# A change to a kernel

A Trainium2 kernel in Tile. Each change is traced through the code before it is run; then its result is given, and at the end why.

## The inputs

From the reference program:

~~~python
D_MODEL = 1024
BATCH = 1
SEQ = 1024
DEPTH = 1
ML_WIDTH = D_MODEL
ML_HEADS = 4
ML_HEAD_DIM = ML_WIDTH // ML_HEADS
ML_CHUNK = 128
CONV_WIDTH = 5
DA_WIDTH = D_MODEL
DA_HEADS = 8
DA_V_DIM = DA_WIDTH // DA_HEADS
DA_QK_DIM = DA_V_DIM // 2
Q_BLOCK = 128
ROPE_THETA = 10000.0
NORM_EPS = 1e-6
SEG_SIZES = (ML_WIDTH,) * 5 + (4 * ML_HEADS,) + (DA_WIDTH,) * 4 + (D_MODEL,) * 2
PROJ_WIDTH = sum(SEG_SIZES)
kernel_name = "hybrid_mlstm_diffattn_gated_block"
_drawn_inputs = setup_inputs
def setup_inputs(seed: int = 0) -> dict:
    key = jax.random.key(seed)
    ks = jax.random.split(key, 14)
    f32 = jnp.float32
    x = jax.random.normal(ks[0], (BATCH, SEQ, D_MODEL), f32)
    positions = (jnp.arange(SEQ, dtype=jnp.int32)[None, :]
                 + jax.random.randint(ks[1], (BATCH, 1), 0, 1024, dtype=jnp.int32))
    norm_g = 1.0 + 0.02 * jax.random.normal(ks[2], (DEPTH, D_MODEL), f32)
    w_in = jax.random.normal(ks[3], (DEPTH, D_MODEL, PROJ_WIDTH), f32) * D_MODEL ** -0.5
    zeros_h = jnp.zeros((ML_HEADS,), f32)
    f_off = jnp.linspace(3.0, 6.0, ML_HEADS, dtype=f32)
    gate_offsets = jnp.stack([zeros_h, f_off, zeros_h, f_off])
    ml_gate_b = 0.1 * jax.random.normal(ks[4], (DEPTH, 4, ML_HEADS), f32) + gate_offsets[None]
    ml_conv_w = jax.random.normal(ks[5], (DEPTH, CONV_WIDTH, 2 * ML_WIDTH), f32) * CONV_WIDTH ** -0.5
    ml_norm_g = 1.0 + 0.02 * jax.random.normal(ks[6], (DEPTH, ML_HEADS, ML_HEAD_DIM), f32)
    da_lambda = 0.1 * jax.random.normal(ks[7], (DEPTH, 4, DA_QK_DIM), f32)
    da_subln_g = 1.0 + 0.02 * jax.random.normal(ks[8], (DEPTH, DA_V_DIM), f32)
    gate_b = 0.02 * jax.random.normal(ks[9], (DEPTH, 2, D_MODEL), f32)
    w_branch_a = jax.random.normal(ks[10], (DEPTH, ML_WIDTH, D_MODEL), f32) * ML_WIDTH ** -0.5
    w_branch_b = jax.random.normal(ks[11], (DEPTH, DA_WIDTH, D_MODEL), f32) * DA_WIDTH ** -0.5
    w_out = jax.random.normal(ks[12], (DEPTH, D_MODEL, D_MODEL), f32) * D_MODEL ** -0.5
    final_g = 1.0 + 0.02 * jax.random.normal(ks[13], (D_MODEL,), f32)
    return {"x": x, "positions": positions, "norm_g": norm_g, "w_in": w_in,
            "ml_gate_b": ml_gate_b, "ml_conv_w": ml_conv_w, "ml_norm_g": ml_norm_g,
            "da_lambda": da_lambda, "da_subln_g": da_subln_g, "gate_b": gate_b,
            "w_branch_a": w_branch_a, "w_branch_b": w_branch_b, "w_out": w_out,
            "final_g": final_g}
def setup_inputs(seed=0):
    import zlib
    import numpy as np
    out = dict(_drawn_inputs(seed))
    spreads = {}
    factors = {'norm_g': 4.497, 'ml_norm_g': 8.0, 'da_subln_g': 8.0, 'gate_b': 8.0, 'final_g': 2.741}
    for name, (base, spread) in spreads.items():
        noise = np.random.default_rng([zlib.crc32(name.encode()), seed]).standard_normal(out[name].shape)
        drawn = base * np.exp(spread * noise) if base else spread * noise
        out[name] = __import__('jax').numpy.asarray(drawn.astype(out[name].dtype))
    for name, factor in factors.items():
        out[name] = (out[name] * factor).astype(out[name].dtype)
    return out
~~~

## The kernel

This version passes the check below. Parts that the changes do not touch are left out, as marked.

~~~python
import numpy as np
import concourse.bass as bass
import concourse.tile as tile
from concourse import mybir
from concourse.masks import make_identity
F32 = mybir.dt.float32
F32R = mybir.dt.float32r
I32 = mybir.dt.int32
AF = mybir.ActivationFunctionType
ALU = mybir.AluOpType
AX = mybir.AxisListType
S = 1024
D = 1024
EPS = 1e-6
NH_A, DH = 4, 256
NH_B = 8
L = 256
# ... lines 18 to 47 left out
TP = 0.109
LAG = dict(Th=2.2, Sh=3.2, PVh=3.7, Mh=8.1, Fh=5.0, qk=14.0, T=6.8, PV=3.7, M=4.5, F=0.4, TTh=1.9, pj=1.6, TT=3.2, POh=1.6,
           PO=1.7, Wh=0.3, W=2.0, STh=2.1, ST=4.9, th=1.8, t=4.1, aq=9.0, outh=6.6, out=14.0, G=18.9)
class Unit:
    __slots__ = ("cost", "fn", "keys", "tag", "hold", "name", "after", "lane")
    def __init__(self, cost, fn, keys=(), tag=None, hold=0.0, name=None, after=(), lane=0):
        self.cost, self.fn, self.keys = cost, fn, keys
        self.tag, self.hold, self.name, self.after, self.lane = tag, hold, name, after, lane
# ... lines 56 to 77 left out
    def add(self, *units):
        for u in units:
            self.put(u)
    def weave(self, *lists):
        lanes = {}
        for i, un in enumerate(lists):
# ... lines 84 to 95 left out
class Block:
# ... lines 97 to 113 left out
    def rsqrt(self, pool, ssq, scale, bias, name, bufs=1):
# ... lines 115 to 127 left out
    def load_raw(self, key):
        if key in self.raws:
            return self.raws[key]
        raw = self.wpool.tile([128, 8, 128], F32, name="raw", tag="raw")
        if key[0] == "ag":
            self.q.dma_start(out=raw[:, :, 0:16], in_=self.A["w_ag"])
        elif key[0] in ("av", "bv"):
            self.q.dma_start(out=wide(raw), in_=self.A["w_" + key[0]][2 * key[1] + key[2]])
        else:
            self.q.dma_start(out=raw, in_=self.A["w_" + key[1]][key[2]])
        self.raws[key] = raw
        return raw
# ... lines 140 to 164 left out
            t = pool.tile([128, 8, 128], F32, name="raw", tag="raw", **({} if p % 2 == 0 else dict(bufs=2)))
# ... lines 166 to 203 left out
    def pair_units(self, p, sink):
        v, a = self.v, self.a
        B = lambda half, o: (self.hH[half][:, o:o + 4], self.hL[half][:, o:o + 4])
        T = lambda i: (self.TH[i], self.TL[i])
        plan = lambda: (B(0, 0), T(1), T(2), T(0), B(0, 4), B(1, 4), T(3))
        box = {}
        u = lambda n, bufs=1: self.s0.tile([128, 512], F32, name=n, tag=n, bufs=bufs)
        def product(f, k0):
            bH, bL = plan()[f]
            if k0 == 0:
                box["ps"] = self.bank("T")
            ps = box["ps"]
            wH, wL = self.wt[("sw", p, f)]
            for k in range(k0, k0 + 2):
                for m, (l, r) in enumerate(((wH, bH), (wH, bL), (wL, bH))):
# ... lines 219 to 222 left out
            if f == 0:
                box["p1"] = u("p1", 2)
                a.copy(box["p1"], ps)
            elif f == 1:
                box["u2"] = u("u2")
                add(box["u2"], box["p1"])
            elif f == 2:
                box["u3"] = u("u3")
                add(box["u3"], box["u2"])
            elif f == 3:
                sink(1, 1, ps, box["u3"])
                add(box["u2"], box["u2"])
            elif f == 4:
                sink(0, 0, ps, box["p1"])
            elif f == 5:
                sink(0, 1, ps, box["u2"])
            elif f == 6:
                sink(1, 0, ps, box["u3"])
        return [Unit(6 * MM, lambda f=f, k0=k0: product(f, k0), (("sw", p, f),)) for f in range(7) for k0 in (0, 2)]
    def big(self, n, dt=F32):
        return self.s0.tile([128, S + 4], dt, name=n, tag="big", bufs=6)
    def plain_sink(self, dst):
        box = {}
        def sink(i, j, ps, rest):
# ... lines 247 to 250 left out
            got.append(j)
# ... lines 252 to 254 left out
    def oz_sink(self, i0):
        v, a, box = self.v, self.a, {}
        def sink(i, j, ps, rest):
# ... lines 258 to 268 left out
            got.append(j)
# ... lines 270 to 273 left out
            self.q.dma_start(out=self.gd_ml[i0], in_=z)
        return sink
    def z_sink(self, h0):
        v, a, box = self.v, self.a, {}
        def sink(i, j, ps, rest):
# ... lines 279 to 287 left out
            got.append(j)
# ... lines 289 to 291 left out
    def conv_sink(self, seg, n):
        v, a, p, box = self.v, self.a, self.p, {}
        def sink(i, j, ps, rest):
# ... lines 295 to 300 left out
            got.append(j)
# ... lines 302 to 313 left out
    def run(self, units):
        order = []
        for u in units:
            for k in u.keys:
                if k not in order:
                    order.append(k)
        last = {}
        for i, u in enumerate(units):
            for k in u.keys:
                last[k] = i
        nxt = 0
        for i, u in enumerate(units):
            if u.keys:
                need = max(order.index(k) for k in u.keys) + 1
                room = lambda k: sum(1 if x[0] == "sw" else 2 for x in self.wt) + (1 if k[0] == "sw" else 2) <= 6
# ... lines 329 to 334 stand in the diff
                    del self.wt[k]
    PIECES = 8
    def proj(self, key, half, done, H=None, name=None):
        box = {}
        step = 24 // self.PIECES
        def piece(i):
            if i == 0:
                box["ps"] = self.psA.tile([128, 512], F32, name="pj", tag="pj", bufs=self.npj)
            ps, (wH, wL) = box["ps"], self.wt[key]
            rows = H or (lambda k: (self.hH[half][:, k, :], self.hL[half][:, k, :]))
            for n in range(i * step, (i + 1) * step):
                k, m = n // 3, n % 3
                rH, rL = rows(k)
                l, r = ((wH, rH), (wH, rL), (wL, rH))[m]
                self.t.matmul(ps, lhsT=l[:, k, :], rhs=r, start=(n == 0), stop=(n == 23))
            if i == self.PIECES - 1:
                done(ps)
        un = [Unit(MM * step, lambda i=i: piece(i), (key,)) for i in range(self.PIECES)]
# ... lines 353 to 362 left out
    def v_units(self, seg, n, done, after=()):
        box = {}
        def piece(s2, g):
            if g == 0:
                box["ps"] = self.psA.tile([128, 2, 256], F32, name="pj", tag="pj", bufs=self.npj)
# ... lines 368 to 372 left out
            for k in range(k0, k0 + 2):
                hH, hL = (x[s // 4][:, 4 * kh + k, c] for x in (self.hH, self.hL))
                for m, (l, r) in enumerate(((hH, wH), (hL, wH), (hH, wL))):
# ... lines 376 to 379 left out
        return sum((self.in_bank([Unit(6 * TP, lambda s2=s2, g=g: piece(s2, g), ((seg, n, (g // 2) % 2),), after=after)
# ... lines 381 to 403 left out
    def norm_gain(self):
        ps = self.bank("T")
# ... lines 406 to 408 left out
    def params(self):
        v, cp = self.v, self.const
        ps = self.bank("T")
# ... lines 412 to 420 left out
    def load_x(self, pool, half):
        if half == 0:
            self.xs = []
        for i in range(4 * half, 4 * half + 4):
            t = pool.tile([128, D], F32, name=f"x{i}", tag=f"x{i}")
            self.q.dma_start(out=t, in_=self.A["x"][0][i * 128:(i + 1) * 128, :])
            self.xs.append(t)
    def norm_x(self, pool, i):
        x = self.xs[i]
        ssq = pool.tile([128, 1], F32, name="ssqx", bufs=2)
        sq = pool.tile([128, D], F32, name="sq", tag="sq", bufs=2)
        self.a.activation(out=sq, in_=x, func=AF.Square, accum_out=ssq)
        rs = self.rsqrt(pool, ssq, 1.0 / D, EPS, f"rs{i}", bufs=2)
        self.v.tensor_scalar(out=x, in0=x, scalar1=rs[:, 0:1], scalar2=None, op0=ALU.mult)
    def transpose_block(self, i):
        if i == 0:
            pj = [self.psA.tile([128, 512], F32, name="pj", tag="pj", bufs=self.npj) for _ in range(2)]
            self.xps = pj + [self.bank("T") for _ in range(6)]
        for k in range(8):
            self.tr(self.xps[k][:, i * 128:(i + 1) * 128], self.xs[i][:, k * 128:(k + 1) * 128])
    def first_parts(self, pool, k):
        f = pool.tile([128, D], F32, name="f", tag=f"x{k}").rearrange("p (i s) -> p i s", i=2)
        self.f[k] = f
        for i in range(2):
            self.p.tensor_tensor(out=f[:, i], in0=self.hH[0][:, k + 4 * i].bitcast(F32), in1=self.hL[0][:, k + 4 * i].bitcast(F32),
                                 op=ALU.add)
    def sums(self, pool, k, half):
        v, p, fb = self.v, self.p, lambda x: x.bitcast(F32)
        f, ps, g = self.f[k], self.xps[k + 4 * half], self.g_in[:, k + 4 * half:k + 4 * half + 1]
        if half == 0:
            self.t12 = t = pool.tile([128, D], F32, name="t12", tag="sq", bufs=2)
            v.scalar_tensor_tensor(out=t[:, 0:512], in0=ps, scalar=g, in1=f[:, 0], op0=ALU.mult, op1=ALU.subtract)
            return
        t1, t2 = self.t12[:, 0:512], self.t12[:, 512:1024]
        v.scalar_tensor_tensor(out=t2, in0=ps, scalar=g, in1=t1, op0=ALU.mult, op1=ALU.subtract)
        p.tensor_tensor(out=f[:, 0], in0=t2, in1=f[:, 0], op=ALU.subtract)
        p.tensor_tensor(out=f[:, 1], in0=f[:, 1], in1=t2, op=ALU.subtract)
# ... lines 458 to 462 left out
        ps = self.bank("T")
# ... lines 464 to 473 left out
    def lam(self, pool):
# ... lines 475 to 482 left out
        self.nlam = self.const.tile([128, 1], F32, name="nlam")
        v.scalar_tensor_tensor(out=self.nlam, in0=v_e[:, 1:2], scalar=-LAMBDA_INIT, in1=v_e[:, 0:1],
                               op0=ALU.add, op1=ALU.subtract)
    def angles(self, pool):
# ... lines 487 to 489 left out
        ps = self.bank("T")
# ... lines 491 to 512 left out
        sn, cs = t3("sn"), t3("cs")
# ... lines 514 to 529 left out
        ps = self.bank("T")
# ... lines 531 to 533 left out
    def ml_gates(self):
# ... lines 535 to 537 left out
        def load():
            X["sm"] = pool.tile([128, S], F32, name="gsm", tag="sq", bufs=2)
            rows = [pool.tile([128, S], F32, name="grow", tag=f"x{6 + i}") for i in range(2)]
            X["slots"] = [rows[i // 4][0:64, (i % 4) * L:(i % 4) * L + L] for i in range(8)]
            X["used"] = 0
# ... lines 543 to 545 left out
        def products(half, part):
            if part == 0:
                X["ps"] = self.psA.tile([128, 512], F32, name="pj", tag="pj", bufs=self.npj)
# ... lines 549 to 551 left out
            for k in range(4 * part, 4 * part + 4):
                a_ = lambda: self.t.matmul(ps[0:48], lhsT=w[:, k, :], rhs=self.hH[half][:, k, :], start=(k == 0), stop=(k == 7))
                b_ = lambda: self.t.matmul(ps[0:16], lhsT=w[:, k, 0:16], rhs=self.hL[half][:, k, :], start=False, stop=False)
# ... lines 555 to 562 left out
        def rows():
            gd = self.dram.tile([16, S], F32, name="gd")
# ... lines 565 to 568 left out
            for d in range(2):
                r = slice(32 * d, 32 * d + 4 * NC)
                q.dma_start(out=ig[r], in_=gd[8 * d:8 * d + 4].rearrange("n (c t) -> (n c) t", t=L))
                q.dma_start(out=x[r], in_=gd[8 * d + 4:8 * d + 8].rearrange("n (c t) -> (n c) t", t=L))
# ... lines 573 to 579 left out
            v.tensor_tensor(out=u, in0=e, in1=u, op=ALU.subtract)
# ... lines 581 to 584 left out
            v.scalar_tensor_tensor(out=lf, in0=x, scalar=0.0, in1=u, op0=ALU.min, op1=ALU.subtract)
# ... lines 586 to 590 left out
            v.tensor_tensor(out=g, in0=ig, in1=b, op=ALU.subtract)
# ... lines 592 to 595 left out
            gg = self.dram.tile([2, 4 * NC, L], F32, name="gg")
# ... lines 597 to 600 left out
            for d in range(2):
                r = slice(32 * d, 32 * d + 32)
                c = L - 1 if d == 0 else 0
                v.tensor_copy(ends[r, 0:1], b[r, c:c + 1])
                v.tensor_copy(ends[r, 1:2], cm[r, c:c + 1])
        def chain():
            ends = X["ends"]
            ps = self.bank("T")
# ... lines 609 to 620 left out
        def weights():
            ig, x, nx, e, u, ln, iu, one = X["slots"]
            b, g, cm, ends = nx, ig, e, X["ends"]
            ps = self.bank("T")
# ... lines 625 to 639 left out
            X["out"] = dict(negM=M, sint=sint, emt=emt, ws=ws)
            X["dcb"] = dcb = small(128)
            v.tensor_copy(dcb, dec.broadcast_to([64, 128]))
        def columns():
            for nm, src in X["out"].items():
                ps = self.bank("T")
# ... lines 646 to 652 left out
            ps = self.bank("T")
# ... lines 654 to 656 left out
        mm = [Unit(8 * MM, lambda h=h, i=i: products(h, i), (("ag",),)) for h in range(2) for i in range(2)]
        mm[-1].name = "gates"
        return [Unit(0.0, load)], mm, [Unit(0.2, chain, name="chain", after=(("gates", 17.0),)),
                                       Unit(0.1, weights, name="weights", after=(("chain", 5.0),)),
                                       Unit(1.0, columns, after=(("weights", 5.0),))]
    def gate_units(self, seg, i):
# ... lines 663 to 668 left out
        return sum((self.proj(key, half, lambda ps, half=half: done(half, ps)) for half in range(2)), [])
    def da_rope(self, h, st):
        A, v, a, p, q = self.A, self.v, self.a, self.p, self.q
        w1 = self.w1
        fb = lambda x: x.bitcast(F32)
        def load(half):
            c = slice(half * 512, (half + 1) * 512)
# ... lines 676 to 708 stand in the diff
            q.dma_start(out=fb(st["k"][:, :, c]), in_=dr[2:4].rearrange("j c i s -> (c i) j s"))
# ... lines 710 to 716 stand in the diff
        def done(s2, ps):
            for i, st in enumerate(sts):
                if s2 == 0:
                    st["v"] = tuple(w1.tile([128, 8, 128], F32R, name=f"v{x}", tag=f"v{x}", bufs=3) for x in "HL")
                vH, vL = (x[:, 2 * s2:2 * s2 + 2, :] for x in st["v"])
                src = ps[:, :, 128 * i:128 * i + 128]
                a.copy(vH, src)
                v.tensor_tensor(out=vL, in0=src, in1=vH.bitcast(F32), op=ALU.subtract)
        return self.v_units("bv", n, done, ((("PV", 2 * n - 2, 3, 1), 0.0),))
    def ml_v(self, n):
        def done(s2, ps):
            t = self.wpool.tile([128, 512], F32, name="vt", tag="gt").rearrange("p (k e) -> p k e", k=2)
            self.a.copy(t, ps)
            self.q.dma_start(out=self.vd[n][:, 2 * s2:2 * s2 + 2, :], in_=t)
        return self.v_units("av", n, done)
    def da_parts(self, h, st):
        v, a, p, q, w1 = self.v, self.a, self.p, self.q, self.w1
        def scores(t, j):
            if t == 0 and j == 0:
                st["Z"] = w1.tile([128, 2, 8], F32, name="Z", tag="Z", bufs=2)
                st["ms"] = w1.tile([128, 8], F32, name="ms", tag="ms", bufs=2)
                st["att"] = w1.tile([128, S], F32, name="att", tag="att", bufs=1)
            qH, qL = st["q", t // 4]
            c = slice((t % 4) * 128, (t % 4) * 128 + 128)
            Z = st["Z"]
            ps = self.bank("S", (128, S))
            for x, first in ((qH, True), (qL, False)):
                for kh in range(2):
                    o = slice(kh * 512, (kh + 1) * 512)
                    self.t.matmul(ps[:, o], lhsT=x[:, j, c], rhs=st["k"][:, j, o], start=first, stop=not first)
            nm = w1.tile([128, 1], F32, name="nm", tag="nm", bufs=3)
# ... lines 748 to 761 stand in the diff
            if t % 2 == 0:
                st["pT", t // 2, g] = (w1.tile([128, 4, 256], F32R, name="pH", tag="pH", bufs=2),
                                       w1.tile([128, 4, 256], F32R, name="pL", tag="pL", bufs=2))
            pH, pL = st["pT", t // 2, g]
            ps = self.bank("T", (128, 4, 128))
# ... lines 767 to 773 stand in the diff
                st["pv"] = self.bank("PV")
            ps = st["pv"]
            pH, pL = st.pop(("pT", t2, g))
            for i in range(4):
                k = 4 * g + i
                for m, (l, r) in enumerate(((vH, pH), (vH, pL), (vL, pH))):
                    self.t.matmul(ps[:, 0:256], lhsT=l[:, k, :], rhs=r[:, i, :], start=(k == 0 and m == 0), stop=(k == 7 and m == 2))
            if g == 1:
                a.copy(st["att"][:, t2 * 256:(t2 + 1) * 256], ps[:, 0:256])
        def load_z():
            for half in range(2):
                st["g", half] = g = w1.tile([128, 512], F32, name="zg", tag="zg", bufs=2)
                q.dma_start(out=g, in_=self.zd[h][:, half * 512:(half + 1) * 512])
        def squares(t2):
            pt = self.bank("PV")
# ... lines 789 to 795 left out
            if t2 == 3:
                zz = w1.tile([128, 8], F32, name="zz", tag="zz", bufs=1)
                Z0 = st["Z"][:, 0, :]
                v.scalar_tensor_tensor(out=zz, in0=Z0, scalar=EPS, in1=Z0, op0=ALU.mult, op1=ALU.mult)
                rs = self.rsqrt(w1, st["ms"], 1.0 / 128.0, zz, "rb")
# ... lines 801 to 805 left out
        def finish():
            rs = st["rs"]
            ps = self.bank("PV")
            self.tr(ps[0:8, 0:128], rs)
            rb = w1.tile([128, 512], F32, name="rsb", tag="rsb", bufs=1)
            rows = rb[0:8, 0:128]
            a.copy(rows, ps[0:8, 0:128])
            st["rsd"] = dr = self.dram.tile([8, 128], F32, name="rsd", tag="rsd", bufs=2)
            q.dma_start(out=dr, in_=rows)
# ... lines 815 to 819 left out
        def scale(half):
            g = st["g", half]
            v.scalar_tensor_tensor(out=g, in0=g, scalar=self.subln, in1=st["rb"], op0=ALU.mult, op1=ALU.mult)
            q.dma_start(out=self.yb[h][:, half * 512:(half + 1) * 512], in_=g)
            if half == 0:
                st["rb"] = w1.tile([128, 512], F32, name="rsb", tag="rsb", bufs=1)
                spread(1)
        return dict(
            S=lambda t, j: Unit(4 * MM, lambda: scores(t, j), tag="S", hold=LAG["Sh"], name=("S", h, t, j), after=((("qk", h), LAG["qk"]),)),
            T=lambda t, g: Unit(4 * TP, lambda: transposes(t, g), tag="T", hold=LAG["Th"], name=("T", h, t, g),
                                after=((("S", h, t, 1), LAG["T"]),)),
            PV=lambda t2, g: Unit(12 * TP, lambda: pv(t2, g), tag="PV" if g == 0 else None, hold=LAG["PVh"], name=("PV", h, t2, g),
# ... lines 832 to 848 stand in the diff
        if prev and t in (4, 5):
            un.append(prev["G"](t - 4))
# ... lines 851 to 865 stand in the diff
            un.append(cur["Z"]())
        return un
    def ml_loads(self, n, st):
        v, a, p, q, w2 = self.v, self.a, self.p, self.q, self.w2
# ... lines 870 to 881 left out
        def split_v():
            st["v"] = vH, vL = tuple(w2.tile([128, 8, DH + 2], F32R, name=f"v{x}", tag=f"v{x}", bufs=1) for x in "HL")
            p.memset(vH[:, :, DH:DH + 2].bitcast(F32), 1.0)
            p.memset(vL[:, :, DH:DH + 2].bitcast(F32), 0.0)
            for s2 in (3, 2, 1, 0):
# ... lines 887 to 890 left out
                a.copy(o(vH), f)
                p.tensor_tensor(out=o(vL), in0=f, in1=o(vH).bitcast(F32), op=ALU.subtract)
        def split_qk(seg):
            f = st[seg[1] + "f"]
            H, Lo = st[seg] = tuple(w2.tile([128, 2, S], F32R, name=f"{seg}{x}", tag=f"{seg}{x}", bufs=1) for x in "HL")
            for i in range(2):
                a.copy(H[:, i, :], f[i])
                p.tensor_tensor(out=Lo[:, i, :], in0=f[i], in1=H[:, i, :].bitcast(F32), op=ALU.subtract)
# ... lines 899 to 902 left out
        do = lambda f, name=None: Unit(0.0, f, name=name)
        return dict(kv=do(fetch_kv), q=do(fetch_q), v=do(split_v), sk=do(lambda: split_qk("ak")), sq=do(lambda: split_qk("aq")),
                    g=do(fetch_g))
    def ml_core(self, n, st):
# ... lines 907 to 910 left out
        def prep():
            st["gb"] = []
            for d in range(2):
# ... lines 914 to 916 left out
                st["gb"].append(t)
            st["ssq"] = w2.tile([128, 8], F32, name="ssq", tag="ssq", bufs=2)
        def weigh(c, d):
# ... lines 920 to 924 left out
            else:
                pt = self.bank("T", (128, NB, DH))
                for b in range(NB):
                    for i in range(2):
                        s = c * L + b * 128
                        self.tr(pt[:, b, i * 128:(i + 1) * 128], st["kf"][i][:, s:s + 128])
            if both and d == 1:
                if c == NC - 2:
                    loc["kn"] = w2.tile([128, NC - 2, NB, DH], F32, name="kn", tag="th", bufs=1)
                a.copy(loc["kn"][:, c - 1], pt)
            for b in range(NB):
                w = gc["ws"][:, row(c), b, d:d + 1]
                a.mul(kH[:, b, :], pt[:, b], w)
                v.scalar_tensor_tensor(out=kL[:, b, :], in0=pt[:, b], scalar=w, in1=kH[:, b, :].bitcast(F32),
                                       op0=ALU.mult, op1=ALU.subtract)
            loc["kw"] = (kH, kL)
        def state(c, d, i):
# ... lines 942 to 944 left out
            prev = loc.get(("C", d, c))
            if i == 0:
                loc["C", d, to] = prev if d == 0 and prev is not None else \
                    w2.tile([128, 2, DH + 2], F32, name=f"C{d}", tag=f"C{d}", bufs=1 if d == 0 else 3)
            C = loc["C", d, to]
            ps = self.bank("T")
# ... lines 951 to 956 left out
            if prev is None:
                v.tensor_copy(C[:, i, :], ps[:, 0:DH + 2])
            else:
                v.scalar_tensor_tensor(out=C[:, i, :], in0=prev[:, i, :], scalar=self.dec[:, d, row(c):row(c) + 1],
                                       in1=ps[:, 0:DH + 2], op0=ALU.mult, op1=ALU.add)
        def split(c):
            for d in range(2):
                if (d, c) in ((0, 0), (1, NC - 1)):
                    continue
                C = loc["C", d, c]
                CH = w2.tile([128, 2, DH + 2], F32R, name=f"CH{d}", tag=f"CH{d}", bufs=1)
                CL = w2.tile([128, 2, DH + 2], F32R, name=f"CL{d}", tag=f"CL{d}", bufs=1)
                a.copy(CH, C)
                p.tensor_tensor(out=CL, in0=C, in1=CH.bitcast(F32), op=ALU.subtract)
                loc["CS", d] = (CH, CL)
        def scores(tt):
            c, b = tt // NB, tt % NB
            ts = slice(tt * 128, tt * 128 + 128)
# ... lines 975 to 977 left out
            cs = slice(c * L, (c + 1) * L)
            pairs = []
            for i in range(2):
                pairs += [(qH[:, i, ts], kH[:, i, cs]), (qH[:, i, ts], kL[:, i, cs]), (qL[:, i, ts], kH[:, i, cs])]
            self.mm(S_ps[:, 0:L], pairs)
            den = w2.tile([128, 2], F32, name="den", tag="den", bufs=3)
            Ws = []
            for d in range(2):
                lo, hi = (0, (b + 1) * 128) if d == 0 else (b * 128, L)
                W = w2.tile([128, L], F32, name=f"W{d}", tag=f"W{d}", bufs=2)
                gb, negM = st["gb"][d][:, c * L:(c + 1) * L], gc["negM"][:, row(c), b, d:d + 1]
# ... lines 989 to 999 left out
        def t_tile(tt):
# ... lines 1001 to 1003 left out
            st["h"].append(w2.tile([128, DH], F32, name="hm", tag="hm", bufs=10))
# ... lines 1005 to 1079 left out
        return dict(prep=do(prep), states=states, split=do(lambda: split(0)),
                    S=lambda t: do(lambda: scores(t)), I=lambda t: do(lambda: t_tile(t)),
                    T=lambda t: do(lambda: transposes(t)), P=lambda t: do(lambda: pv(t)),
                    out=lambda half: [do(lambda i=i: out(i, half)) for i in range(2)])
    def ml_units(self, cores, ld, other):
        un = []
        for n, x in enumerate(cores):
            nxt, last = (cores[n + 1], ld[n + 1]) if n + 1 < len(cores) else (None, None)
# ... lines 1088 to 1119 left out
    def load_y(self, src, i, slot):
        raw = self.wy.tile([128, S], F32, name="yraw", tag="yraw", bufs=2)
        self.q.dma_start(out=raw, in_=src[i])
        h, l = slot("H"), slot("L")
        self.a.copy(h, raw)
        self.v.tensor_tensor(out=l, in0=raw, in1=h.bitcast(F32), op=ALU.subtract)
        return h, l
    def slot(self, which, dt=F32R):
        pool, bufs = {"yb": (self.wy, 16), "mb": (self.wy, 8), "r": (self.wr, 16)}[which]
        return pool.tile([128, S], dt, name="sl_" + which, tag=which, bufs=bufs)
    def mix_units(self, seg, st):
# ... lines 1131 to 1140 left out
        def done(i, half, ps):
# ... lines 1142 to 1150 left out
            v.scalar_tensor_tensor(out=Lo[:, c], in0=m, scalar=0.5, in1=H[:, c].bitcast(F32), op0=ALU.mult, op1=ALU.subtract)
        w = "bb" if seg == "gb" else "ba"
        un = []
        for i in range(8):
            un.append(Unit(0.0, lambda i=i: start(i)))
# ... lines 1156 to 1160 left out
    def load_wo(self, k, st, which):
# ... lines 1162 to 1166 left out
        else:
            raw = self.wy.tile([128, D], F32, name="yraw", tag="yraw", bufs=2)
# ... lines 1169 to 1171 left out
        for c in (slice(0, 512), slice(512, 1024)):
            self.a.copy(h[:, c], raw[:, c])
            self.v.tensor_tensor(out=l[:, c], in0=raw[:, c], in1=h[:, c].bitcast(F32), op=ALU.subtract)
    def out_units(self, st):
        v, a, p, q, A = self.v, self.a, self.p, self.q, self.A
        def begin():
            st["fg"] = self.slot("yb", F32)
            q.dma_start(out=st["fg"], in_=A["final_g"].rearrange("(o d) -> o d", o=1).broadcast_to([128, D]))
        def load(t):
            x = self.wy.tile([128, D], F32, name="xr", tag="tgl", bufs=2)
            q.dma_start(out=x, in_=A["x"][0][t * 128:(t + 1) * 128, :])
            st["x", t] = x
            st["ssq", t] = self.wy.tile([128, 3], F32, name="ssqo", tag="ssqo", bufs=2)
        cuts = lambda t: (0, 512, 1024) if t < 7 else (0, 512, 768, 1024)
        def piece(t, i, g):
            if i == 0 and g == 0 and t + 1 < 8:
                load(t + 1)
# ... lines 1189 to 1192 left out
                st["ps"] = self.psA.tile([128, 512], F32, name="pj", tag="pj", bufs=self.npj)
            ps = st["ps"][:, 0:ct[i + 1] - ct[i]]
            for k in range(2 * g, 2 * g + 2):
                (mH, mL), (h, l) = st["mix", k], st["wo", k]
                for m, (x, y) in enumerate(((mH, h), (mH, l), (mL, h))):
# ... lines 1198 to 1202 left out
            sq = self.wy.tile([128, D], F32, name="sqo", tag="yraw", bufs=2)
# ... lines 1204 to 1207 left out
            if i == n - 2:
                part = self.wy.tile([128, 1], F32, name="part", tag="part", bufs=2)
                v.tensor_reduce(out=part, in_=ssq[:, 0:n - 1], axis=AX.X, op=ALU.add)
                v.tensor_scalar(out=part, in0=part, scalar1=1.0 / D, scalar2=EPS, op0=ALU.mult, op1=ALU.add)
                st["part"] = part
            if i == n - 1:
                rs = self.rsqrt(self.wy, ssq[:, i:i + 1], 1.0 / D, st["part"], "ro")
# ... lines 1215 to 1219 left out
        un = [Unit(0.0, begin), Unit(0.0, lambda: load(0))]
        for t in range(8):
            for i in range(len(cuts(t)) - 1):
                un += [Unit(6 * MM, lambda t=t, i=i, g=g: piece(t, i, g)) for g in range(4)]
        return un
    def build(self):
        tc = self.tc
        opened = {}
        def enter(name, attr, **k):
            def f():
                cm = tc.tile_pool(name=name, bufs=1, reuse_waits="tile", **k)
                setattr(self, "_" + attr, cm.__enter__())
                setattr(self, attr, _Late(self, "_" + attr))
                opened[name] = cm
            setattr(self, attr, _Late(self, "_" + attr))
            return Unit(0.0, f)
        def banks(name, pj, **b):
            ea = enter("pj" + name, "psA", space=bass.MemoryType.PSUM)
            e = enter(name, "psB", space=bass.MemoryType.PSUM)
            self.npj_plan = pj
            return Unit(0.0, lambda: (setattr(self, "banks", b), setattr(self, "npj", pj), ea.fn(), e.fn()))
# ... lines 1241 to 1252 stand in the diff
            self.ya, self.yb, self.zd = dt("ya"), dt("yb"), dt("zd")
            self.cd, self.gd_ml = {"aq": dt("cq"), "ak": dt("ck")}, dt("gm")
            self.rd = [self.dram.tile([128, S], F32, name=f"rd{i}") for i in range(16)]
            self.vd = [self.dram.tile([128, 8, DH], F32, name=f"vd{i}") for i in range(NH_A)]
            self.pairs, sinks, self.praws, self.f = [], [], {}, {}
            def pair(x, y, sink):
                self.pairs.append((x, y))
                sinks.append(sink)
            for i in range(8):
                n, seg = i // 2, ("aq", "ak")[i % 2]
                pair(("rope", 2 * i), ("rope", 2 * i + 1), self.plain_sink(self.rd[2 * i:2 * i + 2]))
                pair((seg, 2 * n), (seg, 2 * n + 1), self.conv_sink(seg, n))
                if i % 2 == 0:
                    pair(("bz", i), ("bz", i + 1), self.z_sink(i))
                pair(("ao", i), ("az", i), self.oz_sink(i))
# ... lines 1268 to 1272 left out
            fill = lambda m: sum((self.gate_units(*gq.pop(0)) for _ in range(m)), [])
            def begin():
                self.hH = [self.hpool.tile([128, 8, 512], F32R, name=f"hH{i}") for i in range(2)]
                self.hL = [self.hpool.tile([128, 8, 512], F32R, name=f"hL{i}") for i in range(2)]
# ... lines 1277 to 1281 left out
                self.load_raw(keys[0])
                self.load_raw(keys[1])
# ... lines 1284 to 1289 left out
            sts = [dict() for _ in range(NH_B)]
            stm = [dict() for _ in range(NH_A)]
            st3 = {}
            w = Weaver()
            w.add(enter("h", "hpool"), enter("tab", "tab", side="right"), enter("tf", "tf", side="right"),
                  enter("p0", "p0", side="right"), banks("ps0", 2, T=6), do(begin))
            k = self.PIECES
# ... lines 1297 to 1303 left out
            gl, gmm, gch = self.ml_gates()
            w.add(*g0[k:], *g1[k:], do(lambda: (self.angles(self.p0), self.lam(self.p0))), *gl, *gmm, *g2)
            w.add(*[do(lambda i=i, g=g: self.tables(i, g), 4 * TP) for i in range(2) for g in range(2)])
            w.add(*gch)
# ... lines 1308 to 1323 stand in the diff
                for t in range(8):
                    w.add(*self.da_cycle(cur, prev, rope[h + 1], t, other))
                    if t == 5 and h + 2 < NH_B:
                        w.add(rope[h + 2]["L"](0))
                prev = cur
            w.add(*stream)
            end = sum((self.da_cycle(None, prev, None, t) for t in range(6)), [])
            w.weave(end[:-3], fill(1))
            more, c = fill(1), self.PIECES // 2
            w.add(*more[:c], end[-3], *more[c:2 * c], end[-2], *more[2 * c:3 * c], end[-1], *more[3 * c:])
            w.add(leave("ps1", "w1", "tab"))
            w.add(enter("w2", "w2", side="right"), banks("ps2", 1, T=2, SS=2, PO=1, I=1))
            ld = [self.ml_loads(n, stm[n]) for n in range(NH_A)]
            cores = [self.ml_core(n, stm[n]) for n in range(NH_A)]
            stream2 = fill(NH_A)
            other = lambda n: [stream2.pop(0) for _ in range(min(n, len(stream2)))]
            w.add(ld[0]["kv"], ld[0]["q"], *self.ml_units(cores, ld, other), *stream2)
            late = [ld[-1]["g"], *cores[-1]["out"](0), *cores[-1]["out"](1)]
            rest = fill(len(gq))
            cut = len(rest) // 4
            w.weave(late, rest[:cut])
            w.add(leave("ps2", "w2"), enter("wy", "wy", side="right"), banks("ps3", 2))
# ... lines 1346 to 1351 stand in the diff
            loads = [do(lambda k=k: st3.__setitem__(("ga", k), self.load_y(self.ya, k, r)), 1.0) for k in range(4)]
            w.add(*passB[:len(passB) // 2])
            w.weave(loads, passB[len(passB) // 2:])
            w.add(*[do(lambda k=k: st3.__setitem__(("ga", k), self.load_y(self.ya, k, yb))) for k in range(4, 8)])
            passA = self.mix_units("ga", st3)
# ... lines 1357 to 1359 left out
            w.weave(loads, passA[k:2 * k - 2 * self.PIECES])
            w.add(*[do(lambda k=k: self.load_wo(k, st3, "w")) for k in (3, 4)])
            w.add(*passA[2 * k - 2 * self.PIECES:])
            w.add(*[do(lambda k=k: self.load_wo(k, st3, "r")) for k in (5, 6, 7)])
# ... lines 1364 to 1370 stand in the diff
    def tile(self, shape, dt, name=None, tag=None):
        return self.pool.tile(shape, dt, name=name, tag=tag, bufs=self.bufs[tag])
class _Late:
    def __init__(self, owner, attr):
        self.owner, self.attr = owner, attr
    def tile(self, *x, **k):
        return getattr(self.owner, self.attr).tile(*x, **k)
_INS = ["x", "positions", "norm_g", "ml_gate_b", "ml_conv_w", "ml_norm_g", "da_lambda", "da_subln_g", "gate_b", "w_out", "final_g"]
def kernel(**inputs):
# ... lines 1380 to 1383 left out
    def add(name, a):
        arrays[f"in_{name}_dram"] = a
        args[name] = nc.dram_tensor(f"in_{name}_dram", a.shape, mybir.dt.from_np(a.dtype), kind="ExternalInput").ap()
# ... lines 1387 to 1392 left out
    args["out"] = nc.dram_tensor("out_dram", (1, S, D), F32, kind="ExternalOutput").ap()
# ... lines 1394 to 1397 left out
~~~

## The check

Each version is built for the chip and then run in the instruction-level simulator with its race detector on. The run must end, and the outputs must be finite and agree with the reference within bounds. A version can fail by a data race, a semaphore race, a deadlock, NaN or inf, wrong values, a read of memory that it has not written, or a refusal by the build. The simulator fills memory that was never written with NaN and refuses most reads of bytes that still belong to an earlier tile. Tile gives a tile its slot at its first write; tiles of one tag take their slots in the order in which the code first writes them, while other ready work may be reordered; a deadlock over slots is found when the kernel is built.

## Change 1, to the kernel above

~~~diff
--- before.py
+++ after.py
@@ -329,6 +329,8 @@
                 while nxt < len(order) and (order[nxt][0] != "sw" or hasattr(self, "_s0")) and (nxt < need or nxt <= need + (4 if order[nxt][0] == "sw" else 1) and room(order[nxt])):
                     self.load_w(order[nxt])
                     nxt += 1
+                    if nxt < len(order) and order[nxt][0] != "sw":
+                        self.load_raw(order[nxt])
             u.fn()
             for k in u.keys:
                 if last[k] == i:
@@ -676,33 +678,36 @@
             st["ab", half] = ab = [w1.tile([128, 512], F32, name=n, tag=n, bufs=1) for n in ("ra", "rb")]
             for i in range(2):
                 q.dma_start(out=ab[i], in_=self.rd[2 * h + i][:, c])
-        def rotate(half):
+        tt = lambda out, i0, i1, op: p.tensor_tensor(out=out, in0=i0, in1=i1, op=op)
+        def turn(half, step):
             c = slice(half * 512, (half + 1) * 512)
             x, y = st["ab", half]
             cs, sn = self.cosT[:, c], self.sinT[:, c]
-            hH = w1.tile([128, 2, 512], F32R, name="hH", tag="rH", bufs=1)
-            m = w1.tile([128, 2, 512], F32, name="m", tag="rL", bufs=1)
-            tt = lambda out, i0, i1, op: p.tensor_tensor(out=out, in0=i0, in1=i1, op=op)
-            tt(m[:, 0], y, sn, ALU.mult)
-            tt(m[:, 1], x, sn, ALU.mult)
-            tt(x, x, cs, ALU.mult)
-            tt(y, y, cs, ALU.mult)
-            tt(x, x, m[:, 0], ALU.subtract)
-            tt(y, y, m[:, 1], ALU.add)
-            hL = w1.tile([128, 2, 512], F32R, name="hL", tag="rL", bufs=1)
-            for i, z in enumerate((x, y)):
-                a.copy(hH[:, i, :], z)
-                tt(hL[:, i, :], z, fb(hH[:, i, :]), ALU.subtract)
-            if half == 0:
-                st["k"] = w1.tile([128, 2, S], F32R, name="kst", tag="kst", bufs=2)
-            dr = self.dram.tile([4, 4, 32, 512], F32, name="stk", tag="stk", bufs=2)
+            if step == 0:
+                st["m"] = m = w1.tile([128, 2, 512], F32, name="m", tag="rL", bufs=1)
+                tt(m[:, 0], y, sn, ALU.mult)
+                tt(m[:, 1], x, sn, ALU.mult)
+            elif step == 1:
+                tt(x, x, cs, ALU.mult)
+                tt(y, y, cs, ALU.mult)
+            elif step == 2:
+                tt(x, x, st["m"][:, 0], ALU.subtract)
+                tt(y, y, st["m"][:, 1], ALU.add)
+            else:
+                st["hl"] = hH, hL = [w1.tile([128, 2, 512], F32R, name=f"h{n}", tag=f"r{n}", bufs=1) for n in "HL"]
+                for i, z in enumerate((x, y)):
+                    p.tensor_copy(hH[:, i, :], z)
+                    tt(hL[:, i, :], z, fb(hH[:, i, :]), ALU.subtract)
+        def store(half):
+            st["stk", half] = dr = self.dram.tile([4, 4, 32, 512], F32, name="stk", tag="stk", bufs=2)
             for g in range(4):
-                for x, y in ((hH, 0), (hL, 2)):
+                for x, y in zip(st["hl"], (0, 2)):
                     q.dma_start(out=dr[g, y:y + 2].rearrange("c i s -> i c s"), in_=fb(x[32 * g:32 * g + 32]))
-            st["stk", half] = dr
         def fetch(half):
             c = slice(half * 512, (half + 1) * 512)
             dr = st["stk", half]
+            if half == 0:
+                st["k"] = w1.tile([128, 2, S], F32R, name="kst", tag="kst", bufs=2)
             qH = w1.tile([128, 2, 512], F32R, name="qH", tag="qH", bufs=3)
             qL = w1.tile([128, 2, 512], F32R, name="qL", tag="qL", bufs=3)
             st["q", half] = (qH, qL)
@@ -710,7 +715,8 @@
             for o in range(2):
                 for x, y in ((qH, 0), (qL, 2)):
                     q.dma_start(out=fb(x[64 * o:64 * o + 64]), in_=dr[0:2, y:y + 2].rearrange("j c i s -> (c i) j s"))
-        return dict(L=lambda half: Unit(0.0, lambda: load(half)), R=lambda half: Unit(0.0, lambda: rotate(half)),
+        return dict(L=lambda half: Unit(0.0, lambda: load(half)), R=lambda half, *steps: Unit(0.0, lambda: [turn(half, x) for x in steps]),
+                    D=lambda half: Unit(0.0, lambda: store(half)),
                     F=lambda half: Unit(0.0, lambda: fetch(half), name=("qk", h) if half else None))
     def da_v(self, n, sts):
         a, v, w1 = self.a, self.v, self.w1
@@ -748,14 +754,14 @@
             v.tensor_reduce(out=nm, in_=ps, axis=AX.X, op=ALU.max, negate=True)
             e = w1.tile([128, S], F32, name=f"e{j}", tag=f"e{j}", bufs=2 if j == 0 else 1)
             a.activation(out=e, in_=ps, func=AF.Exp, bias=nm[:, 0:1], accum_out=Z[:, j, t:t + 1])
-            st["e", j] = e
-            if j == 1:
-                e0 = st["e", 0]
-                r = w1.tile([128, 1], F32, name="r", tag="r", bufs=1)
-                v.reciprocal(out=r, in_=Z[:, 1, t:t + 1])
-                v.tensor_scalar(out=r, in0=r, scalar1=Z[:, 0, t:t + 1], scalar2=self.nlam[:, 0:1], op0=ALU.mult, op1=ALU.mult)
-                v.scalar_tensor_tensor(out=e0, in0=e, scalar=r[:, 0:1], in1=e0, op0=ALU.mult, op1=ALU.add)
-                st["p", t] = e0
+            st["e", t, j] = e
+        def combine(t):
+            e0, e, Z = st.pop(("e", t, 0)), st.pop(("e", t, 1)), st["Z"]
+            r = w1.tile([128, 1], F32, name="r", tag="r", bufs=1)
+            v.reciprocal(out=r, in_=Z[:, 1, t:t + 1])
+            v.tensor_scalar(out=r, in0=r, scalar1=Z[:, 0, t:t + 1], scalar2=self.nlam[:, 0:1], op0=ALU.mult, op1=ALU.mult)
+            v.scalar_tensor_tensor(out=e0, in0=e, scalar=r[:, 0:1], in1=e0, op0=ALU.mult, op1=ALU.add)
+            st["p", t] = e0
         def transposes(t, g):
             pt = st["p", t]
             s = slice((t % 2) * 128, (t % 2) * 128 + 128)
@@ -767,7 +773,7 @@
             for i in range(4):
                 self.tr(ps[:, i, :], pt[:, (4 * g + i) * 128:(4 * g + i + 1) * 128])
             a.copy(pH[:, :, s], ps)
-            v.tensor_tensor(out=pL[:, :, s], in0=ps, in1=pH[:, :, s].bitcast(F32), op=ALU.subtract)
+            st["ev", t, g] = lambda: v.tensor_tensor(out=pL[:, :, s], in0=ps, in1=pH[:, :, s].bitcast(F32), op=ALU.subtract)
         def pv(t2, g):
             vH, vL = st["v"]
             if g == 0:
@@ -832,17 +838,24 @@
                                   after=((("T", h, 2 * t2 + 1, g), LAG["PV"]),)),
             M=lambda t2: Unit(2 * TP, lambda: squares(t2), tag="PV", hold=LAG["Mh"], name=("M", h, t2),
                               after=((("PV", h, t2, 1), LAG["M"]), (("z", h if t2 == 3 else -1), 0.0))),
+            C=lambda t: Unit(0.0, lambda: combine(t)),
+            E=lambda t, g: Unit(0.0, lambda: st.pop(("ev", t, g))()),
             G=lambda half: Unit(0.0, lambda: scale(half), name=("G", h, half)),
             Z=lambda: Unit(0.0, load_z, name=("z", h)),
             F=lambda: Unit(TP, finish, tag="PV", hold=LAG["Fh"], after=((("M", h, 3), LAG["F"]),)))
     @staticmethod
     def da_cycle(cur, prev, nxt, t, other=lambda n: []):
-        before = cur if t > 0 else prev
+        before, second = cur if t > 0 else prev, cur if t > 1 else prev
         un = []
-        if nxt:
-            un += {0: [nxt["R"](0), nxt["L"](1)], 3: [nxt["R"](1), nxt["F"](0)], 6: [nxt["F"](1)]}.get(t, [])
         if cur:
             un.append(cur["S"](t, 0))
+        if before:
+            un.append(before["C"]((t - 1) % 8))
+        if second and (cur or t < 2):
+            un.append(second["E"]((t - 2) % 8, 1))
+        if nxt:
+            un += {0: [nxt["R"](0, 0)], 1: [nxt["R"](0, 1)], 2: [nxt["R"](0, 2, 3), nxt["L"](1)], 3: [nxt["D"](0), nxt["R"](1, 0, 1)],
+                   4: [nxt["F"](0), nxt["R"](1, 2, 3)], 5: [nxt["D"](1)], 6: [nxt["F"](1)]}.get(t, [])
         own = cur if t >= 4 else prev
         if own and t % 2 == 0:
             un.append(own["M"]((t // 2 - 2) % 4))
@@ -851,15 +864,17 @@
         own = cur if t >= 3 else prev
         pair = ((t - 1) // 2 - 1) % 4
         if own and t % 2 == 1:
-            un += [own["PV"](pair, 0), own["PV"](pair, 1)]
-        un += other(4 if t % 2 == 0 else 1)
+            un.append(own["PV"](pair, 0))
+        un += other(4 if t % 2 == 0 else 2)
         if before:
-            un.append(before["T"]((t - 1) % 8, 0))
+            un += [before["T"]((t - 1) % 8, 0), before["E"]((t - 1) % 8, 0)]
         if cur:
             un.append(cur["S"](t, 1))
         if prev and t == 3:
             un.append(prev["F"]())
-        un += other(1 if t % 2 == 0 else 2)
+        if own and t % 2 == 1:
+            un.append(own["PV"](pair, 1))
+        un += other(2 if t % 2 == 0 else 0)
         if before:
             un.append(before["T"]((t - 1) % 8, 1))
         if cur and t == 6:
@@ -1241,12 +1256,22 @@
         def leave(*names):
             return Unit(0.0, lambda: [opened.pop(x).__exit__(None, None, None) for name in names
                                       for x in ((name, "pj" + name) if name.startswith("ps") else (name,))])
+        E_ = mybir.EngineType
+        kept = []
+        def keep(*engines):
+            def f():
+                if kept:
+                    kept.pop().__exit__(None, None, None)
+                if engines:
+                    kept.append(tc.manual_schedule(engines=set(engines)))
+                    kept[0].__enter__()
+            return Unit(0.0, f)
+        ordered, unordered = keep(E_.PE, E_.Activation, E_.DVE, E_.Pool), keep(E_.PE)
         do = lambda f, cost=0.0: Unit(cost, f)
         pool = lambda *x, **k: tc.tile_pool(*x, **k)
         with pool(name="const", bufs=1) as self.const, \
                 pool(name="dram", bufs=1, space=bass.MemoryType.DRAM) as self.dram, \
-                pool(name="wts", bufs=1) as wp, \
-                tc.manual_schedule(engines={mybir.EngineType.PE}):
+                pool(name="wts", bufs=1) as wp:
             self.wpool = _Pool(wp, dict(raw=2, wH=3, wL=3, gt=1))
             dt = lambda n: [self.dram.tile([128, S], F32, name=f"{n}{i}") for i in range(8)]
             self.tg = {"ga": dt("tga"), "gb": dt("tgb")}
@@ -1308,16 +1333,20 @@
             w.add(leave("p0"), enter("s0", "s0", side="right"), *g3)
             for i in range(len(self.pairs)):
                 w.add(*self.pair_units(i, sinks[i]))
+            w.add(ordered)
             w.add(leave("ps0", "s0", "tf"), enter("w1", "w1", side="right"), banks("ps1", 1, S=2, T=2, PV=1))
             w.banks.update(S=2, T=2)
             parts = [self.da_parts(h, sts[h]) for h in range(NH_B)] + [None]
             rope = [self.da_rope(h, sts[h]) for h in range(NH_B)] + [None]
-            w.add(rope[0]["L"](0), rope[0]["R"](0), rope[0]["L"](1), rope[0]["F"](0), rope[0]["R"](1), rope[0]["F"](1), rope[1]["L"](0))
             stream = self.da_v(0, sts[0:2]) + fill(2)
             for n in range(NH_A):
                 stream += self.ml_v(n) + (self.da_v(n + 1, sts[2 * n + 2:2 * n + 4]) if n + 1 < NH_A else fill(2))
             other = lambda n: [stream.pop(0) for _ in range(min(n, len(stream)))]
-            w.add(*other(len(self.da_v(0, sts[0:2])) + 4 * self.PIECES - 4))
+            x = rope[0]
+            for y in (x["L"](0),), (x["R"](0, 0, 1),), (x["R"](0, 2, 3), x["L"](1)), (x["D"](0), x["R"](1, 0, 1)), \
+                    (x["F"](0), x["R"](1, 2, 3)), (x["D"](1),), (x["F"](1), rope[1]["L"](0)):
+                w.add(*y, *other(8))
+            w.add(*other(4))
             prev = None
             for h in range(NH_B):
                 cur = parts[h]
@@ -1346,6 +1375,7 @@
             yb = lambda x: self.slot("yb")
             loads = [do(lambda k=k: st3.__setitem__(("gb", k), self.load_y(self.yb, k, yb)), 1.0) for k in range(8)]
             w.weave(loads, rest[cut:])
+            w.add(unordered)
             w.add(leave("h"), enter("wr", "wr"))
             passB = self.mix_units("gb", st3)
             r = lambda x: self.slot("r")
@@ -1364,7 +1394,7 @@
             w.add(*self.out_units(st3))
             w.add(leave("ps3"), leave("wr"), leave("wy"))
             units = w.out
-            self.run(units)
+            self.run([keep(E_.PE), *units, keep()])
 class _Pool:
     def __init__(self, pool, bufs):
         self.pool, self.bufs = pool, bufs
~~~

### Trace

1. The diff, hunk by hunk.
 - `run`: after each `load_w`, a `load_raw` of the next non-"sw" key (tag `raw`, 2 slots).
 - `da_rope`: `rotate` becomes `turn(half, step)` and `store(half)`; tags `rH`, `rL`, DRAM tag `stk`. `kst` moves into `fetch(0)`, and the copy into `hH` moves from `a` to `p`.
 - `scores`: the combination of e0 and e1 moves into `combine(t)`; tags `e0` (2), `e1` (1), `r` (1).
 - `transposes`: the `pL` subtraction becomes a stored closure, run by unit `E`; PSUM tag `T` (2).
 - `da_cycle`: places C, E and the rope steps, and separates `PV(pair, 0)` from `PV(pair, 1)`; PSUM tag `PV` (1).
 - `build`: `keep` wraps `tc.manual_schedule`. It holds PE throughout, plus Activation, DVE and Pool between `ordered` and `unordered`. The start of the attention stream is rewritten.

2. `load_raw(order[nxt])`. It returns early when the key is already in `self.raws`, and otherwise takes a `raw` slot. One raw tile ahead with two slots leaves one for the key being converted. The body of `load_w` is left out, so its use of the raw tile cannot be read. Within the printed lines the count is 2 of 2.

3. Does `turn` use `rL` in a safe order? Half 0, step 0 first writes `m` in `rL`. Step 2 holds the last reads, `st["m"][:, 0]` and `st["m"][:, 1]`. Step 3 first writes `hL`, also `rL`, after them. `D(0)` reads `st["hl"]`, and `R(1, 0, 1)`, which writes the next `m`, follows `D(0)` in the t = 3 list and in the opening loop. Half 1 runs steps 2 and 3 at t = 4 and `D(1)` at t = 5. Each slot's last reader precedes the next writer. `ra` and `rb` are reloaded by `L(1)` after step 3 of half 0. `p.tensor_copy(hH[:, i, :], z)` has SBUF on both sides, which GpSimd may use.

4. Does any reader of `st["k"]` or `st["stk", half]` come before its writer? `fetch(0)` makes `kst` and `D(0)` comes before `F(0)`; `fetch(1)` fills the second half, after `D(1)`. For head 0 the opening list ends with `x["F"](1)` before the first cycle. For head h+1, `F(1)` falls at t = 6 of head h. That holds.

5. e tiles, middle trip t = 4. `S(4,0)` writes `e0` for 4 while `e0` for 3 is live (2 slots). `C(3)` reads both e tiles of 3 and leaves p(3) in `e0`. `S(4,1)` writes `e1` after `C(3)`, so its single slot is free. `T(3,0)` and `T(3,1)` read p(3) inside cycle 4, and `S(5,0)` then takes that slot. At t = 0 of the next head `before` is `prev` and `C((0-1) % 8)` is `C(7)`; the pops match the keys `("e", t, j)`.

6. E closures. `T(t-1,0)` is followed at once by `E(t-1,0)`. `T(t-1,1)` gets its E in cycle t+1, through `second["E"]((t - 2) % 8, 1)`. At t = 0 that is E(6,1) of `prev`, at t = 1 E(7,1) of `prev`, at t = 2 E(0,1) of `cur`. For the closing cycles with `cur` None, the test `(cur or t < 2)` still gives 6 and 7. The T banks: `T(t-1,1)` holds one slot until E in cycle t+1, the other is freed by `E(t-1,0)`, so `T(t,0)` finds one. The closure binds `pH`, `pL`, `ps` and `s` of its own call.

7. `pH`/`pL`, 2 slots each. At t = 3, `PV(0,0)` pops `("pT", 0, 0)` before `T(2,0)` first writes a new pair. `PV(0,1)` pops `("pT", 0, 1)` before `T(2,1)`. `E(1,1)` is earlier in cycle 3, so `pL` is complete when `PV(0,1)` reads it.

8. The bank of tag `PV`. `pv` with g = 0 does `st["pv"] = self.bank("PV")`, and g = 1 continues the same accumulation: `start=(k == 0 and m == 0), stop=(k == 7 and m == 2)`. Its only reader is `a.copy(st["att"]..., ps[:, 0:256])` under `if g == 1`. So the tile lives from `PV(pair,0)` to the end of `PV(pair,1)`. The pool is `banks("ps1", 1, S=2, T=2, PV=1)`: pj 1 bank, S 2 x 4 KiB = 4 banks, T 2, PV 1, in all 8. There is no second PV bank, and the Trainium skill gives 8 banks per partition.
 Does another user of the tag now lie between the two halves? Odd t only. M is issued at even t, so it does not. F is issued by `if prev and t == 3: un.append(prev["F"]())`, which stands after `S(t, 1)` and before the new `un.append(own["PV"](pair, 1))`.

9. Run by hand, head 0: `prev` is None, so no F, and t = 3, 5, 7 pass. Head 1, t = 3: `own = cur`, `pair = ((3 - 1) // 2 - 1) % 4 = 0`. The PE order is PV(0,0) of head 1, other units, T(2,0), S(3,1), F of head 0, PV(0,1) of head 1. `finish` does `ps = self.bank("PV")` and `self.tr(ps[0:8, 0:128], rs)`: a new tile of the tag, whose first write is that transpose. It needs the slot of head 1's `st["pv"]`. That slot is released only after the twelve matmuls of PV(0,1) and their copy, and those matmuls come after the transpose on PE.

10. Can anything let PV(0,1) go first? `ordered` keeps PE, Activation, DVE and Pool under `manual_schedule` through this phase, and PE was already there before the diff. So the transpose is not passed by later matmuls. In the removed order, `un += [own["PV"](pair, 0), own["PV"](pair, 1)]` closed the tile before F. The body of `Weaver.put` is left out; `add` hands it the units one by one in list order, and F's `after` names only M(3) of head 0, issued at t = 2. Nothing printed moves F past PV(0,1).

11. Remaining places. In the closing cycles `cur` is None, so at t = 3 `own` is None and F stands alone. `keep` exits the old schedule before it enters the next, and `self.run([keep(E_.PE), *units, keep()])` closes the last. Operands in `combine` are unchanged.

12. Weighing. The slot cycle at head 1, t = 3 follows from one PV bank and a fixed PE order: F's transpose waits for a release that needs PV(0,1), and PV(0,1) waits behind the transpose. It does not depend on timing and would be met at build time. The rope, e, T and pH changes close. The reservation is the unseen `Weaver.put`. The forecast is a deadlock over the PV slot.

Verdict before the run: it deadlocks (chance of passing: 5 in 100).

### Result

The version deadlocked.

~~~text
DeadlockException: Deadlock detected!
Tile zg_6887 (needed by I-6888, InstDMACopy from kernel.py::792) is waiting for a slot of tag 'zg' (without tag= or offset=, a tile's tag is its name) of pool 'w1' (bufs=2); all of that tag's slots are held by zg_6131, zg_6133.
Tile raw_7048 (needed by I-7049, InstDMACopy from kernel.py::135) is waiting for a slot of tag 'raw' (without tag= or offset=, a tile's tag is its name) of pool 'wts' (bufs=2); all of that tag's slots are held by raw_6291, raw_7010.
Tile PV_6575 (needed by I-6576, InstMatmult from kernel.py::113) is waiting for a slot of tag 'PV' (without tag= or offset=, a tile's tag is its name) of pool 'ps1' (bufs=1); all of that tag's slots are held by PV_6532.
Tile ra_7171 (needed by I-7173, InstDMACopy from kernel.py::680) is waiting for a slot of tag 'ra' (without tag= or offset=, a tile's tag is its name) of pool 'w1' (bufs=1); all of that tag's slots are held by ra_6794.
Tile rb_7172 (needed by I-7174, InstDMACopy from kernel.py::680) is waiting for a slot of tag 'rb' (without tag= or offset=, a tile's tag is its name) of pool 'w1' (bufs=1); all of that tag's slots are held by rb_6795.
If the tiles on a line above must be live at the same time, raise bufs= for their tag or give some of them another tag.
  line 1424, in kernel: with tile.TileContext(nc) as tc:
~~~

## Trying a fix

Steps 8 to 10 found this fault: `PV_6575`, needed by the transpose I-6576 of `finish`, waits for the only slot of tag `PV` in pool `ps1`, held by `PV_6532`, the next head's open accumulation. The waits on `zg`, `raw`, `ra` and `rb` concern later tiles, likely stalled behind it.

~~~diff
--- before.py
+++ after.py
@@ -871,8 +871,8 @@
         if cur:
             un.append(cur["S"](t, 1))
+        if own and t % 2 == 1:
+            un.append(own["PV"](pair, 1))
         if prev and t == 3:
             un.append(prev["F"]())
-        if own and t % 2 == 1:
-            un.append(own["PV"](pair, 1))
         un += other(2 if t % 2 == 0 else 0)
         if before:
~~~

`PV(0, 1)` now closes its bank before `finish` asks for it, and `M` remains in even trips, so no user of the tag stands inside an open pair. `PV(pair, 1)` still precedes `T(t - 1, 1)`, which needs its `pH` slot. No tile is added. The remaining risks are a second cycle among the four ordered engines through left-out lines, and the rounding of the Pool copy into `hH`. Both look smaller than the fault removed. Chance of passing: 85 in 100.

The patched version passed the check.

The pass confirms that the patched order has no slot deadlock and that the Pool copy into `hH` keeps the values within the bounds; the patched version was not run on a chip. The patch cures the fault: both halves of `PV` stay apart, and F only moves behind the second. What it gives up is F's place in the gap. The run does not test the other hunks singly. The other waits were only called likely to stall behind this one; the pass bears that out, since moving F alone removed them all.

## Why change 1 failed

A tile of a one-slot tag keeps the slot until its last access. A new tile of the tag deadlocks when the fixed engine order puts its first write before an instruction that the old tile's release still needs: here F's transpose stands on PE before the matmuls of `PV(0, 1)`, and the copy that ends the old tile needs those matmuls. The slot count and the order come from the code, and the message bears them out. Before the change the two halves of `pv` stood next to each other, and F came after the pair.

On a chip. The build stops while the instructions are being ordered, so no program exists and nothing reaches a chip.

The trace in hindsight. The trace's forecast of a deadlock was right, by the right cause. Steps 8 and 9 decided it and hold. The pair index 0, the twelve matmuls, the eight banks and M(3) at t = 2 recount correctly.

Two steps rested on left-out code. Step 10 could not see `Weaver.put`; the message's PV line fits the list order. Step 2 could not see `load_w`; the `raw` line does not make the prefetch a cause, since the patched version keeps it. The same pass agrees with the rope, e, T and pH closures of steps 3 to 7 in the simulator, though no run tested them singly.

To carry over. When a change moves apart the units that use one tile, as with the two halves of this accumulation, list every other taker of the tile's tag that now falls between them, and check the tag's slot count against the fixed engine order.
